# A change to a kernel

A Trainium2 kernel in raw Bass. Each change is traced through the code before it is run; then its result is given, and at the end why.

## The inputs

From the reference program:

~~~python
D_MODEL = 1024
BATCH = 1
SEQ = 256
DEPTH = 2
N_A_LAYERS = DEPTH // 2
N_B_LAYERS = DEPTH - N_A_LAYERS
CONV_WIDTH = 31
DIFF_HEADS = 8
DIFF_HEAD_DIM = 64
DIFF_V_DIM = 2 * DIFF_HEAD_DIM
ROT_DIM = DIFF_HEAD_DIM // 4
ROPE_THETA = 500000.0
Q_BLOCK = 128
MEM_TOKENS = 256
MEM_HEADS = 4
MEM_HEAD_DIM = D_MODEL // MEM_HEADS
FFN_HIDDEN = -(-(8 * D_MODEL) // (3 * 256)) * 256
RMS_EPS = 1e-6
LN_EPS = 1e-5
SUBLN_EPS = 1e-5
DEPTH_2 = 1
HEAD_DIM = 64
N_HEADS = D_MODEL // HEAD_DIM
NSA_HEADS = N_HEADS // 2
SWA_HEADS = N_HEADS - NSA_HEADS
NSA_KV = 2
NSA_GROUP = NSA_HEADS // NSA_KV
SWA_KV = 2
SWA_GROUP = SWA_HEADS // SWA_KV
MIX_WIDTH = (NSA_HEADS + SWA_HEADS) * HEAD_DIM
SWA_WINDOW = 128
NSA_WINDOW = 512
CMP_LEN = 32
CMP_STRIDE = 16
CMP_HIDDEN = 256
SLC_BLOCK = 64
SLC_TOPK = 16
NSA_BRANCHES = 3
BAND_QBLOCK = 128
SLC_QCHUNK = 64
D_FF = 2816
CONV_WIDTH_2 = 3
ROPE_THETA_2 = 10000.0
NEG = -1e30
BIG = 1e9
IN_WIDTH = int(sum(IN_SIZES))
def setup_inputs(seed=0):
    out = dict(first_inputs(seed))
    for name, value in second_inputs(seed + 1).items():
        if name != "x":
            out[name + "_2"] = value
    return out
def setup_inputs(seed=0):
    import zlib
    import numpy as np
    out = dict(_drawn_inputs(seed))
    spreads = {}
    factors = {'norm_mix': 3.047,
     'norm_mem': 8.0,
     'conv_b_pw1': 4.466,
     'conv_ln_b': 3.877,
     'kv_norm': 3.374,
     'diff_lambda_q1': 3.781,
     'diff_lambda_k1': 5.542,
     'diff_lambda_q2': 2.847,
     'diff_lambda_k2': 5.1,
     'diff_subln_g': 3.686,
     'swa_sinks_2': 4.062,
     'conv_b_2': 3.345}
    for name, (base, spread) in spreads.items():
        noise = np.random.default_rng([zlib.crc32(name.encode()), seed]).standard_normal(out[name].shape)
        drawn = base * np.exp(spread * noise) if base else spread * noise
        out[name] = __import__('jax').numpy.asarray(drawn.astype(out[name].dtype))
    for name, factor in factors.items():
        out[name] = (out[name] * factor).astype(out[name].dtype)
    return out
~~~

## The kernel

This version passes the check below. Parts that the changes do not touch are left out, as marked.

~~~python
import concourse.bass as bass
from concourse import mybir
from contextlib import ExitStack, contextmanager
import math
import numpy as np
F32 = mybir.dt.float32
F32R = mybir.dt.float32r
BF16 = mybir.dt.bfloat16
I32 = mybir.dt.int32
U32 = mybir.dt.uint32
ALU = mybir.AluOpType
ACT = mybir.ActivationFunctionType
AX_X = mybir.AxisListType.X
P = 128
# ... lines 15 to 17 left out
DC = D // P
FF = 2816
FC = FF // P
KC = 8
MB = 256
# ... lines 23 to 37 left out
PI_IN = 3.1415925
RMS_EPS, LN_EPS, SUBLN_EPS = 1e-6, 1e-5, 1e-5
CONV_ACT = (8, 4)
HALF = KC // 2
PLAN = [
    ("pw1", 8, 8), ("memk", 4, 4), ("memv", 8, 8), ("pw2", 4, 4),
    ("memq0", 4, 4), ("attn_mem0", 0, 4), ("memo0", 4, 4), ("gu0", 22, 22), ("down0", 12, 4),
    ("diffk", 4, 4), ("diffq", 4, 4), ("diffv", 4, 4), ("memk1", 4, 0), ("attn_diff", 0, 8), ("diffo", 4, 4),
    ("memq1", 4, 4), ("attn_mem1", 0, 4), ("memo1", 4, 4), ("gu1", 22, 22), ("down1", 12, 4),
    ("win", 8, 8), ("winv", 1, 1), ("cmp", 4, 0), ("wins", 1, 0), ("attn_nsa", 0, 8), ("wout", 4, 4),
    ("up2", 22, 22), ("down2", 12, 4),
]
WHOLE = ("memk", "memv", "memk1")
T0, G0, L0 = {}, {}, {}
_t = _g = _l = 0
for _name, _nt, _ng in PLAN:
    T0[_name], G0[_name], L0[_name] = _t, _g, _l
    _t, _g = _t + _nt, _g + _ng
    _l += 0 if _name in WHOLE else _nt
TILES, SPLIT = _t, _l
NTILES = {n: t for n, t, _ in PLAN}
WHOLE_TILES = [T0[_n] + _k for _n in WHOLE for _k in range(NTILES[_n])]
WHOLE0, WHOLE1 = T0["memk"], T0["memv"] + NTILES["memv"]
def split_before(t):
    return t - sum(w < t for w in WHOLE_TILES)
# ... lines 63 to 78 left out
class Chain:
    def __init__(self, eng, sem):
        self.eng, self.sem, self.base, self.k, self.i, self.per = eng, sem, 0, 0, None, 0
# ... lines 82 to 84 left out
    def mark(self, ins):
        ins.then_inc(self.sem, 1)
        self.k += 1
        return self.k
    def wait(self, k):
        at = self.base + k
        self.eng.wait_ge(self.sem, at if self.i is None else self.i * self.per + at)
# ... lines 92 to 115 left out
class Steps:
    def __init__(self, sem, steps):
        self.sem, self.first, self.n = sem, {}, dict(steps)
# ... lines 119 to 124 left out
def build(nc, weights, consts, x_in, mem_in, positions, out):
    ctx = ExitStack()
    with ctx:
        def sb(name, shape, dt=F32, where=ctx):
            return where.enter_context(nc.sbuf_tensor(name, shape, dt))
        def sem(name):
            return ctx.enter_context(nc.semaphore(name))
        raw = [sb(f"raw{j}", [P, KC, MB]) for j in range(2)]
        whi = [sb(f"whi{j}", [P, KC, MB], F32R) for j in range(2)]
        wlo = [sb(f"wlo{j}", [P, KC, MB], F32R) for j in range(2)]
# ... lines 135 to 141 left out
        H2hi, H2lo = H2[:, 0, :, :], H2[:, 1, :, :]
        MEM = sb("MEM", [P, DC, S])
# ... lines 144 to 155 left out
        ones = sb("ones", [P, P])
# ... lines 157 to 189 left out
        gain_rows = {"g_post2": MEM[:, 4:8, :], "g_fpost2": MEM[:, 0:4, :]}
# ... lines 191 to 193 left out
        acc = [ctx.enter_context(nc.psum_tensor(f"acc{j}", [P, 2, S], F32)) for j in range(2)]
        sc = ctx.enter_context(nc.psum_tensor("sc", [P, 4, 2 * S], F32))
        tp = ctx.enter_context(nc.psum_tensor("tp", [P, 2 * S], F32))
        st = ctx.enter_context(nc.psum_tensor("st", [P, 2 * S], F32))
        tap_sums = sc[:, 0, 0:S], sc[:, 1, 0:S]
        turned_of = [PT, MEM[:, 0:4, :].rearrange("p (b a) s -> p b (a s)", b=2)]
        halves = lambda bank: bank.rearrange("p (a b) -> p a b", a=2)
        late_part = {2: halves(sc[:, 2, :]), 3: halves(sc[:, 3, :])}
        out_sums = [halves(sc[:, 0, :]), halves(sc[:, 1, :]), acc[0][:, :, :], acc[1][:, :, :]]
        out_weights = [(whi[0], wlo[0]), (whi[1], wlo[1]), (Hhi, Hlo),
                       (KVr[:, 8:16, :], KVr[:, 24:32, :])]
        first_acc = tp[:, :].rearrange("p (a b) -> p a b", a=2)
        second_tp = acc[1][:, :, :].rearrange("p a b -> p (a b)")
        last_rows = [acc[1][:, 0, :], sc[:, 0, 0:S]]
        raw_loaded = [sem(f"raw_loaded{j}") for j in range(2)]
        cst_loaded, mem_loaded, pos_loaded = (sem(n) for n in ("cst_loaded", "mem_loaded", "pos_loaded"))
        x_loaded = [sem(f"x_loaded{p}") for p in range(4)]
        head_loaded, lo_head = sem("head_loaded"), sem("lo_head")
        ones_ready = sem("ones_ready")
        chunks_summed, ln_joined = sem("chunks_summed"), sem("ln_joined")
        part_done, part_taken, mix_out = sem("part_done"), sem("part_taken"), sem("mix_out")
        held_loaded = [sem(f"held_loaded{j}") for j in range(2)]
        hi_out, lo_dve = sem("hi_out"), sem("lo_dve")
        tile_done, acc_free = sem("tile_done"), sem("acc_free")
        s_given, s_taken, s_sq, s_h = sem("given"), sem("taken"), sem("sq_ready"), sem("h_ready")
        stat_ready, rt_ready, spread_ready, st_used = (sem(n) for n in ("stat_ready", "rt_ready", "spread_ready", "st_used"))
        gain_loaded, first_tap, late_free = sem("gain_loaded"), sem("first_tap"), sem("late_free")
        tokens_ready, hid_turned, hid_copied = sem("tokens_ready"), sem("hid_turned"), sem("hid_copied")
        s_done, nb_ready, exp_done, p_ready = sem("s_done"), sem("nb_ready"), sem("exp_done"), sem("p_ready")
        t_done, pt_ready, pv_done = sem("t_done"), sem("pt_ready"), sem("pv_done")
        rot_used, turned_zero = sem("rot_used"), sem("turned_zero")
        partner_in = [sem(f"partner_in{j}") for j in range(3)]
        consts_ready, conv_done, hid_ready, cmp_mm, cmp_ready = (sem(n) for n in ("consts_ready", "conv_done", "hid_ready", "cmp_mm", "cmp_ready"))
        x_final, out_done, u_ready = sem("x_final"), sem("out_done"), sem("u_ready")
        squares_summed, pairs_joined = sem("squares_summed"), sem("pairs_joined")
        rows_scaled = sem("rows_scaled")
        rows_loaded, x_turned, h_turned = sem("rows_loaded"), sem("x_turned"), sem("h_turned")
        prod_ready, prod_used, conv_share = sem("prod_ready"), sem("prod_used"), sem("conv_share")
        dve_chain, act_chain, pool_chain = sem("dve_chain"), sem("act_chain"), sem("pool_chain")
# ... lines 233 to 238 left out
        sq = Steps(s_sq, [("mix0", 4), ("ln", 4), ("pw2", 4), ("memo0", 4), ("down0", 4), ("attn_diff", 8), ("diffo", 4),
                          ("memo1", 4), ("down1", 4), ("attn_nsa", 8), ("wout", 4), ("post", 4), ("down2", 5)])
# ... lines 241 to 252 left out
        ROT0 = {"diffk": 0, "diffq": 4, "win": 8}
        ROTS = {"diffk": 4, "diffq": 4, "win": 7}
        ROT_SLOT = {"diffk": 8, "diffq": 0, "win": 0}
        APART = {"diffk": 8, "diffq": 8, "win": 2}
        KC_SLOT, Q_SLOT, KS_SLOT, KW_SLOT, KSW_SLOT, VC_SLOT = 0, 2, 10, 11, 12, 14
# ... lines 258 to 260 left out
        def mem_units(layer):
            units = []
            for h in range(MEM_HEADS):
# ... lines 264 to 271 left out
                for e in range(2):
                    u["PV"] += [((slice(0, P), e * S, S), MKV[:, kv + kt, e * P:(e + 1) * P],
# ... lines 274 to 332 left out
        def tiles_done(name):
            return T0[name] + NTILES[name]
        block = ctx.enter_context(nc.Block())
        @block.sync
        def _(sp):
# ... lines 338 to 340 left out
            tile_of = lambda t: weights[t].rearrange("p (k m) -> p k m", k=KC)
            for p in range(4):
                sp.dma_start(X[:, 2 * p:2 * p + 2, :], cols(x_in)[:, 2 * p:2 * p + 2, :]).then_inc(x_loaded[p], 16)
            sp.dma_start(raw[0][:, 0:HALF, :], tile_of(0)[:, 0:HALF, :]).then_inc(head_loaded, 16)
            sp.dma_start(raw[0][:, HALF:KC, :], tile_of(0)[:, HALF:KC, :]).then_inc(raw_loaded[0], 16)
            sp.dma_start(raw[1][:, :, :], tile_of(1)).then_inc(raw_loaded[1], 16)
            sp.dma_start(cst[:, gains:NCONST], consts[:, gains:NCONST]).then_inc(cst_loaded, 16)
            sp.dma_start(PT[:, 0, 0:S].bitcast(I32), positions.partition_broadcast(P)).then_inc(pos_loaded, 16)
            def load(i, j):
                t = tile_of(2 * i + j) if isinstance(i, int) else \
                    weights[bass.ds(2 * i + j, 1)].rearrange("o p (k m) -> p (o k) m", k=KC)
                sp.dma_start(raw[j][:, :, :], t).then_inc(raw_loaded[j], 16)
            def behind_split(first, end, done=1):
                with sp.Fori(first // 2 + done, end // 2 + 1) as i:
                    for j in range(2):
                        sp.wait_ge(lo_dve, 2 * i + (j - 1 - (first - split_before(first))))
                        load(i, j)
            def behind_whole(first, end):
                with sp.Fori(first // 2 + 1, end // 2 + 1) as i:
                    for j in range(2):
                        sp.wait_ge(tile_done, 2 * i + (j - 1))
                        load(i, j)
            late = T0["memk1"]
# ... lines 364 to 366 left out
            sp.dma_start(MEM[:, :, :], cols(mem_in)).then_inc(mem_loaded, 16)
            behind_split(0, WHOLE0, 2)
            sp.wait_ge(tile_done, T0["pw1"] + 8)
            for j in range(2):
                sp.dma_start(held[j][:, :, :], tile_of(T0["memv"] + 6 + j)).then_inc(held_loaded[j], 16)
            behind_whole(WHOLE0, WHOLE1 - 4)
            for j in range(2):
                sp.wait_ge(tile_done, T0["memv"] + 4 + j + 1)
                sp.sem_inc(raw_loaded[j], 16)
                load(WHOLE1 // 2, j)
            behind_split(WHOLE1, late - 2)
            sp.wait_ge(tile_done, T0["diffq"] + 4)
            sp.dma_start(MEM[:, :, :], cols(mem_in)).then_inc(mem_loaded, 16)
            behind_split(late - 2, late)
            behind_whole(late, late + 4)
            behind_split(late + 4, TILES - 2)
            for tt in range(NT):
                for half in range(2):
                    sp.wait_ge(x_final, 2 * tt + half + 1)
                    sp.dma_start(out[tt * P:(tt + 1) * P, half * 2 * S:(half + 1) * 2 * S].rearrange("p (a b) -> p a b", a=2),
                                 M2[:, 4 * tt + 2 * half:4 * tt + 2 * half + 2, :]).then_inc(out_done, 16)
            sp.wait_ge(out_done, 4 * 16)
        @block.gpsimd
        def _(pool):
            pc = Chain(pool, pool_chain)
            def sum_squares(name):
                q = SQF if name == "pre2" else SQ
# ... lines 394 to 419 left out
        @block.tensor
        def _(pe):
            ident = C("ident")
            def three(dst, w, wl, x, xl, first, last):
                pe.matmul(dst, w, x, start=first, stop=False)
                pe.matmul(dst, w, xl, start=False, stop=False)
                return pe.matmul(dst, wl, x, start=False, stop=last)
            def tile_in(t):
                pe.wait_ge(lo_dve, t + 1)
            def late_keys(k, part):
                if part == 0:
                    pe.wait_ge(mem_loaded, 2 * 16)
                    pe.wait_ge(raw_loaded[k % 2], 16 * ((T0["memk1"] + k) // 2 + 1))
                    if k:
                        pe.wait_ge(late_free, k)
                m = part // 2
                for c in range(4 * (part % 2), 4 * (part % 2) + 4):
                    mm = pe.matmul(acc[1][:, m, :], raw[k % 2][:, c, m * P:(m + 1) * P], MEM[:, c, :],
                                   start=c == 0, stop=c == KC - 1)
                if part == 3:
                    mm.then_inc(tile_done, 1)
            def whole(j, name, i, per, k, turned=False, src=None, between=None):
                t = T0[name] + k
                if src is None:
                    pe.wait_ge(raw_loaded[j], 16 * (per // 2) * i + 16 * (t // 2 + 1))
                else:
                    pe.wait_ge(held_loaded[j], 16)
                src = raw[j] if src is None else src
                pe.wait_ge(acc_free, per * i + (G0[name] + k + 1))
                for m in range(2):
                    o = slice(m * P, (m + 1) * P)
                    if m and between:
                        between()
                    for c in range(KC):
                        w, x = src[:, c, :], MEM[:, c, :]
                        mm = pe.matmul(acc[j][:, m, :], x[:, o] if turned else w[:, o], w if turned else x,
                                       start=c == 0, stop=c == KC - 1)
                mm.then_inc(tile_done, 1)
            def columns(j, xhi, xlo, m, ks=range(KC), turned=False, first=True, last=True, to=None):
                o = slice(m * P, (m + 1) * P)
                for k in ks:
                    w, wl, x, xl = whi[j][:, k, :], wlo[j][:, k, :], xhi[:, k, :], xlo[:, k, :]
                    a, z = first and k == ks[0], last and k == ks[-1]
                    dst = (acc[j] if to is None else to)[:, m, :]
                    if turned:
                        mm = three(dst, x[:, o], xl[:, o], w, wl, a, z)
                    else:
                        mm = three(dst, w[:, o], wl[:, o], x, xl, a, z)
                return mm
            def stage(name, xhi, xlo, turned=False, source=None, norm_name=None, before_pair=None):
                start = 0
                to = first_acc if norm_name else None
                if source is not None:
# ... lines 473 to 475 left out
                    else:
                        tile_in(L0[name])
                    if not norm_name:
                        pe.wait_ge(acc_free, G0[name] + 1)
                    if h.n[source] == 4:
                        for p in range(4):
# ... lines 482 to 484 left out
                            if name == "pw1" and p == 2:
                                tile_in(L0[name])
                            for m in range(2):
                                mm = columns(0, xhi, xlo, m, range(2 * p, 2 * p + 2), first=p == m == 0, last=p == 3 and m == 1, to=to)
                    else:
                        pe.wait_ge(s_h, h.at(source))
                        for m in range(2):
                            mm = columns(0, xhi, xlo, m, to=to)
                    mm.then_inc(tile_done, 1)
# ... lines 494 to 504 left out
                    pe.wait_ge(acc_free, G0[name] + 2)
                    columns(1, xhi, xlo, 0)
                    columns(1, xhi, xlo, 1).then_inc(tile_done, 1)
# ... lines 508 to 513 left out
                for begin, end in spans:
                  if begin == end:
                      continue
                  with loop(pe, end, begin) as i:
                    for j in range(2):
                        tile_in(2 * i + (L0[name] + j))
                        pe.wait_ge(acc_free, 2 * i + (G0[name] + j + (0 if norm_name and begin == 1 and j == 0 else 1)))
                        for m in range(2):
                            mm = columns(j, xhi, xlo, m, turned=turned)
                        mm.then_inc(tile_done, 1)
            def down(name, source, turned=False):
                def group(i, g, follow=False):
                    pe.wait_ge(acc_free, 2 * i + (G0[name] + g + 1))
                    for part in range(3):
# ... lines 528 to 544 left out
                        mm.then_inc(tile_done, 1)
# ... lines 546 to 557 left out
            def to_tokens(name):
                pe.wait_ge(st_used, N0[name] + 1)
                pe.wait_ge(acc_free, G0[{"attn1": "diffk", "pre2": "win"}[name]] + 3)
# ... lines 561 to 618 left out
            def attention(name, steps={}, between={}, between_step=None):
# ... lines 620 to 622 left out
                for s in range(len(units) + 3):
                    if s in steps:
                        steps[s]()
                    if s < len(units):
# ... lines 627 to 633 left out
                        for m, (products, masks) in enumerate(u.get("S", ())):
                            dst = sc[:, 2 * (n % 2) + m, :]
# ... lines 636 to 638 left out
                        for m, (products, masks) in enumerate(u.get("S", ())):
                            dst = sc[:, 2 * (n % 2) + m, :]
# ... lines 641 to 644 left out
                    if 2 <= s < len(units) + 2:
# ... lines 646 to 660 left out
                        for m, c0, w, to in u.get("T", ()):
                            mm = pe.transpose(tp[0:w, to:to + P], E[:, n % 3, m, c0:c0 + w], ident)
                        mm.then_inc(t_done, 1)
                    if s >= 3 and units[s - 3]["kind"] != "cmp":
                        u, n = units[s - 3], u0 + s - 3
                        g = G0[name] + u["group"]
                        pe.wait_ge(pt_ready, n + 1)
                        pe.wait_ge(acc_free, g + (1 if "mem" in name else 2))
                        if u["kind"] == "nsa":
                            mm = nsa_values(u, n)
                        for (rows, c0, w), v, (kn, p0, pw), first, last in u.get("PV", ()):
                            dst = acc[g % 2 if "mem" in name else 0][:, :, :].rearrange("p a b -> p (a b)")
                            mm = pe.matmul(dst[rows, c0:c0 + w], v, PT[0:kn, n % 2, p0:p0 + pw], start=first, stop=last)
                        mm.then_inc(pv_done, 1)
                    if s in between:
                        between_step(*between[s])
                    while summed < 8 and s >= ends[summed] + 7 and (name == "attn_diff" or s == 18):
                        group_stats(name, summed)
                        summed += 1
                while summed < 8:
                    group_stats(name, summed)
                    summed += 1
            def meanwhile(n):
                for _ in range(n):
                    pe.matmul(sc[:, 3, 0:P], ones[:, :], ones[:, :], start=True, stop=True)
            pe.wait_ge(ones_ready, 1)
            meanwhile(32)
            stage("pw1", Hhi, Hlo, source="x0", norm_name="mix0")
            pe.wait_ge(mem_loaded, 16)
            with loop(pe, 2) as i:
                for j in range(2):
                    whole(j, "memk", i, 2, j)
            def value_tile(k, between=None):
                whole(k % 2, "memv", 0, 8, k, turned=True, src=held[k % 2] if k >= 6 else None, between=between)
            def ln_mean():
                pe.wait_ge(st_used, N0["ln_mu"])
                pe.wait_ge(chunks_summed, 1)
                pe.matmul(st[:, 0:S], ones[:, :], chunk_sum, start=True, stop=True).then_inc(stat_ready, 1)
# ... lines 699 to 708 left out
            for layer, before in ((0, "pw2"), (1, "diffo")):
                stage(f"memq{layer}", Hhi, Hlo, source=before, norm_name=f"mem{layer}")
                pe.wait_ge(acc_free, G0[f"attn_mem{layer}"] + 2)
                attention(f"attn_mem{layer}")
# ... lines 713 to 718 left out
                stage("diffq", H2hi, H2lo)
                to_tokens("attn1")
                stage("diffv", Hhi, Hlo, turned=True)
                pe.wait_ge(acc_free, G0["attn_diff"] + 2)
                pe.wait_ge(rot_used, ROT0["win"])
                attention("attn_diff", between={0: (0, 0), 1: (0, 1), 2: (0, 2), 3: (0, 3), 5: (1, 0), 7: (1, 1), 9: (1, 2), 11: (1, 3),
                                                13: (2, 0), 15: (2, 1), 17: (2, 2), 18: (2, 3)},
                          between_step=late_keys)
                for part in range(4):
                    late_keys(3, part)
                pe.wait_ge(late_free, 4)
                spread("sub", [(2 * hd + tt, sc[:, hd // 2, (hd % 2) * S + tt * P:][:, 0:P])
# ... lines 731 to 734 left out
            tile_in(L0["winv"])
            pe.wait_ge(acc_free, G0["winv"] + 1)
            for m in range(2):
                mm = columns(0, Hhi, Hlo, m, turned=True)
            mm.then_inc(tile_done, 1)
            def hidden_part(n):
                kv, j = n // 2, (T0["cmp"] + n) % 2
# ... lines 742 to 750 left out
                mm.then_inc(tile_done, 1)
            def sparse_values(m):
# ... lines 753 to 756 left out
                if m:
                    mm.then_inc(tile_done, 1)
# ... lines 759 to 780 left out
            def heads_part(t, heads, dst, ms=range(2)):
                hi, lo = out_weights[t]
                tile_in(L0["wout"] + t)
                for k, c in enumerate(heads):
                    for m in ms:
                        o = slice(m * P, (m + 1) * P)
                        mm = three(dst[:, m - ms[0], :], Ohi[:, c, o], Olo[:, c, o], hi[:, c, :], lo[:, c, :],
# ... lines 788 to 802 left out
            def nsa_part(t):
                if t < 2:
                    pe.wait_ge(exp_done, LAST_UNIT + 1)
                elif t == 2:
                    pe.wait_ge(acc_free, G0["wout"] + 2)
# ... lines 808 to 811 left out
                heads_part(t, (0, 1, 2, 3), out_sums[t]).then_inc(tile_done, 1)
            pe.wait_ge(acc_free, G0["attn_nsa"] + 2)
            attention("attn_nsa", {5: turn_hidden, 7: compressed, 8: lambda: pe.wait_ge(cmp_ready, 1),
# ... lines 815 to 818 left out
            def turn_x(p):
                if p < 2:
                    pe.wait_ge(acc_free, G0["wout"] + p + 3)
                else:
                    pe.wait_ge(part_taken, p + 3)
                for tt in range(NT):
                    for k in range(2):
                        mm = pe.transpose(sc[:, p, tt * S + k * P:][:, 0:P], X[:, 2 * p + k, tt * P:(tt + 1) * P], ident)
                mm.then_inc(x_turned, 1)
            def turn_sum(p):
                pe.wait_ge(s_given, given.at("post", p + 1))
                for k in range(2):
                    for tt in range(NT):
                        mm = pe.transpose(sc[:, p, k * S + tt * P:][:, 0:P], MG[:, 4 * tt + p, k * P:(k + 1) * P], ident)
                mm.then_inc(h_turned, 1)
            def sums_turned(p):
                if p == 0:
                    turn_sum(0)
                if p < 3:
                    turn_sum(p + 1)
            nsa_part(0)
            pe.wait_ge(pt_ready, LAST_UNIT + 1)
            for t in range(1, 4):
                nsa_part(t)
            for p in range(4):
                turn_x(p)
            stage("up2", Hhi, Hlo, source="post", norm_name="fpre2", before_pair=sums_turned)
            down("down2", "up2", turned=True)
        @block.scalar
        def _(act):
            ac = Chain(act, act_chain)
            def split(load, j, done=None, between=None):
                act.wait_ge(raw_loaded[j], load)
                if done is not None:
                    act.wait_ge(tile_done, done)
                act.activation(whi[j][:, 0:HALF, :], raw[j][:, 0:HALF, :], ACT.Copy).then_inc(hi_out, 1)
                if between:
                    between()
                act.activation(whi[j][:, HALF:KC, :], raw[j][:, HALF:KC, :], ACT.Copy).then_inc(hi_out, 1)
            def out_weight_half(t, half):
                tt = T0["wout"] + t
                k = slice(half * HALF, (half + 1) * HALF)
                if not half:
                    act.wait_ge(raw_loaded[t % 2], 16 * (tt // 2 + 1))
                    act.wait_ge(tile_done, T0["wins"] + 1)
                act.activation(out_weights[t][0][:, k, :], raw[t % 2][:, k, :], ACT.Copy).then_inc(hi_out, 1)
            def ahead(name, i, per, k, last=False, between=None):
                t = T0[name] + k
                if not last and not (isinstance(i, int) and per * i + t + 2 in WHOLE_TILES):
                    split(16 * (per // 2) * i + 16 * (t // 2 + 2), (T0[name] + k) % 2, per * i + (t + 1), between)
            def acc_out(name, g):
                act.wait_ge(acc_free, g + (G0[name] + 3))
            def hi_scaled(dst, src, gain, g0):
                for c in range(2):
                    ins = act.activation(dst[:, c, :], src[:, c, :], ACT.Copy, scale=gain(g0 + c))
# ... lines 874 to 878 left out
            def square_sums(name, k, srcs):
                if k == 0 and name != "post2":
                    act.wait_ge(s_sq, sq.at({"fpre2": "wout", "fpost2": "post"}[name]))
# ... lines 882 to 884 left out
            def last_down():
                for t in range(4):
# ... lines 887 to 889 left out
                    if t < 3:
                        act.wait_ge(rows_scaled, t + 1)
                        square_sums("fpost2", t, [acc[t % 2][:, tt, :] for tt in range(NT)])
# ... lines 893 to 895 left out
                    act.wait_ge(tile_done, T0["down2"] + 3 * t + 3)
# ... lines 897 to 923 left out
                                weights(ks[-1:])
            def plain(name):
                turns = NTILES[name] // 2
                for i in range(turns):
                    for j in range(2):
                        rotated = 2 * i + j < ROTS.get(name, 0)
                        if rotated:
                            as_it_is(name, 2 * i + j)
                        ahead(name, i, 2, j)
                        if rotated:
                            partners(name, 2 * i + j)
            def as_it_is(name, k):
                at = ROT_SLOT[name] + 2 * k
                act.wait_ge(tile_done, T0[name] + k + 1)
                src = first_acc if k == 0 and name != "diffq" else acc[k % 2][:, :, :]
                act.activation(A[:, at:at + 2, :], src, ACT.Copy).then_inc(acc_free, 1)
            def partners(name, k):
                n, at, every = ROT0[name] + k, ROT_SLOT[name] + 2 * k, APART[name]
                act.wait_ge(acc_free, G0[name] + k + 3)
                if n == 0:
                    act.wait_ge(turned_zero, 1)
                if n >= 3:
                    act.wait_ge(rot_used, n - 2)
                for half in range(2):
                    act.dma_start(E[half::every, n % 3, :, :], A[1 - half::every, at:at + 2, :]).then_inc(partner_in[n % 3], 16)
            def late_keys(k):
                act.wait_ge(tile_done, T0["memk1"] + k + 1)
                act.activation(pair(MKV, DC + 2 * k), acc[1][:, :, :], ACT.Copy).then_inc(late_free, 1)
            def ffn(name, func):
                conv = name == "up2"
                src = E[:, 1, :, :] if conv else TU[:, :, 2:2 + S]
                def hidden(i):
                    act.wait_ge(s_given, 2 * i + given.at(name, 2) if conv else i + given.at(name, 1))
                    act.activation(pair(FH, 2 * i), src, ACT.Copy).then_inc(s_taken, 1)
                def tap(i, j, src):
                    def first():
                        acc_out(name, 2 * i + j)
                        for c in range(2):
                            w = cst[:, bass.ds(12 * i + (C0["cw2"][0] + 6 * j + 3 * c), 1)]
                            ins = act.activation(E[:, j, c, :], src[:, c, 0:S], ACT.Copy, scale=w)
# ... lines 964 to 985 left out
            def attention(name, steps={}):
                units, u0 = ATTN[name], U0[name]
                def copy_probabilities(u, n):
                    act.wait_ge(t_done, n + 1)
                    if u["kind"] == "nsa":
                        act.wait_ge(pv_done, values_done(n - 2))
                        for b, bank in enumerate((tp[:, :], second_tp)):
                            to, frm = (t.rearrange("p (m k) -> p m k", m=2)[:, :, 0:u["keys"]] for t in (turned_of[n % 2][:, b, :], bank))
# ... lines 994 to 996 left out
                    if u["kind"] == "cmp":
                        act.activation(CT, tp[:, :], ACT.Copy).then_inc(pt_ready, 1)
# ... lines 999 to 1006 left out
                    act.activation(a, b, ACT.Copy).then_inc(pt_ready, 1)
                for s in range(len(units) + 5):
# ... lines 1009 to 1037 left out
                    if s >= 5 and units[s - 5]["last"]:
                        g = units[s - 5]["group"]
                        acc_out(name, g)
                        if "mem" in name:
                            act.activation(Ohi[:, 2 * g:2 * g + 2, :], A[:, 2 * g:2 * g + 2, :], ACT.Copy).then_inc(s_taken, 1)
                        else:
                            slot = units[s - 5]["slot"]
                            to = slot - (Q_SLOT if name == "attn_nsa" else 0)
                            if name == "attn_nsa":
                                act.activation(Ohi[:, to, :], A[:, slot, :], ACT.Copy, scale=C("g_out2", to, 1)).then_inc(s_taken, 1)
                            act.activation(SQ[:, to, :], A[:, slot, :], ACT.Square).then_inc(s_sq, 1)
# ... lines 1049 to 1054 left out
            act.activation(whi[0][:, 0:HALF, :], raw[0][:, 0:HALF, :], ACT.Copy).then_inc(hi_out, 1)
            act.wait_ge(raw_loaded[0], 16)
            act.activation(whi[0][:, HALF:KC, :], raw[0][:, HALF:KC, :], ACT.Copy).then_inc(hi_out, 1)
# ... lines 1058 to 1101 left out
            act.wait_ge(acc_free, G0["memk"] + 2)
            def key_tile(k):
                act.wait_ge(tile_done, T0["memk"] + k + 1)
                act.activation(pair(MKV, 2 * k), acc[k % 2][:, :, :], ACT.Copy).then_inc(acc_free, 1)
            def value_tile(k):
                act.wait_ge(tile_done, T0["memv"] + k + 1)
                act.activation(pair(MKV, 2 * DC + 2 * k), acc[k % 2][:, :, :], ACT.Copy).then_inc(acc_free, 1)
# ... lines 1109 to 1127 left out
            pw2 = 16 * (T0["pw2"] // 2 + 1)
# ... lines 1129 to 1135 left out
            for p in range(4):
# ... lines 1137 to 1139 left out
                act.activation(Ohi[:, 2 * p:2 * p + 2, :], SQ[:, 2 * p:2 * p + 2, :], ACT.Copy).then_inc(s_taken, 1)
# ... lines 1141 to 1149 left out
            for layer in range(2):
                plain(f"memq{layer}")
                attention(f"attn_mem{layer}")
                residual(f"memo{layer}", 2, [(Hhi, f"g_ffn{layer}")])
                ffn(f"gu{layer}", ACT.Silu)
                if layer == 1:
                    break
                residual("down0", 6, [(Hhi, "g_kv"), (H2hi, "g_mix1")])
                plain("diffk")
                plain("diffq")
                plain("diffv")
                attention("attn_diff", {5: lambda: late_keys(0), 12: lambda: late_keys(1)})
                late_keys(2)
                ahead("memk1", 0, 4, 2)
                late_keys(3)
                gain_row("g_post2")
                for p in range(4):
                    act.wait_ge(s_given, given.at("sub", p + 1))
                    act.activation(Ohi[:, 2 * p:2 * p + 2, :], A[:, 2 * p:2 * p + 2, :], ACT.Copy,
                                   scale=gsub[:, 0:1]).then_inc(s_taken, 1)
                ahead("memk1", 0, 4, 3)
                residual("diffo", 2, [(Hhi, "g_mem1")])
            residual("down1", 6, [(Hhi, "g_both")])
            plain("win")
            def window_blocks(kv):
                act.wait_ge(s_given, given.at("z", kv + 1))
                act.activation(FHf[:, 2 * kv * 480:(2 * kv + 1) * 480], ZT, ACT.Copy).then_inc(s_taken, 1)
# ... lines 1177 to 1188 left out
            def last_weights():
                for half in range(2):
                    out_weight_half(3, half)
            def piece(n):
                act.wait_ge(part_done, n + 1)
                act.activation(M2[:, 4 * (n % 2) + n // 2, :], st[:, S:2 * S], ACT.Copy).then_inc(part_taken, 1)
            attention("attn_nsa", {1: first_blocks_done, 2: lambda: ahead("cmp", 0, 4, 1), 3: lambda: ahead("cmp", 0, 4, 2),
# ... lines 1196 to 1198 left out
            up = 16 * (T0["up2"] // 2 + 1)
            act.activation(ske[:, 0, 0:1], gsub[:, 0:1], ACT.Gelu_apprx_tanh)
            for t in (2, 3):
                act.wait_ge(part_done, t + 3)
                act.activation(M2[:, t::4, :], late_part[t], ACT.Copy).then_inc(part_taken, 1)
            split(up, 0, T0["wout"] + 1)
            for t in range(4):
                acc_out("wout", t)
                square_sums("post2", t, [M2[:, 4 * tt + t, :] for tt in range(NT)])
                if t == 1:
                    split(up, 1, T0["wout"] + 2)
            for p in range(5):
                if p < 4:
                    act.wait_ge(h_turned, p + 1)
                    hi_scaled(pair(Hhi, 2 * p), halves(sc[:, p, :]), gcol("g_fpre2"), 2 * p).then_inc(s_taken, 1)
# ... lines 1214 to 1219 left out
        def _(dve):
# ... lines 1221 to 1223 left out
            def lower(j, after, between=None, head=False):
# ... lines 1225 to 1232 left out
                dve.tensor_tensor(out=wlo[j][:, HALF:KC, :], in0=raw[j][:, HALF:KC, :], in1=f(whi[j][:, HALF:KC, :]),
                                  op=ALU.subtract).then_inc(lo_dve, 1)
            def out_weight_half(t, half):
                k = slice(half * HALF, (half + 1) * HALF)
                dve.wait_ge(hi_out, 2 * split_before(T0["wout"] + t) + half + 1)
# ... lines 1238 to 1241 left out
            def ahead(name, i, per, k, last=False, between=None):
                t = T0[name] + k + 2
                if not last and not (isinstance(i, int) and per * i + t in WHOLE_TILES):
                    lower((T0[name] + k) % 2, 2 * per * i + 2 * (split_before(t) + 1), between)
            def tile(name, i, per, k):
                dve.wait_ge(tile_done, per * i + (T0[name] + k + 1))
# ... lines 1248 to 1253 left out
            def out_acc(ins):
                ins.then_inc(acc_free, 1)
# ... lines 1256 to 1308 left out
            def last_down():
                dve.wait_ge(rows_loaded, 2 * 16)
                for t in range(4):
# ... lines 1312 to 1322 left out
                    dve.tensor_tensor(out=M2[:, t::4, :], in0=acc[t % 2][:, :, :], in1=gain_row("g_fpost2", t), op=ALU.mult)                        .then_inc(rows_scaled, 1)
# ... lines 1324 to 1326 left out
                    dve.sem_inc(acc_free, 1)
                    if t == 1:
                        ahead("down2", i, 6, ks[-1])
            def residual(name, per, outs):
                for start, stop in [(0, 2)]:
                    with loop(dve, stop, start) as i:
                        for g in range(2):
# ... lines 1334 to 1340 left out
                            if name == "pw2":
                                dve.scalar_tensor_tensor(out=pair(X, c)[:, 0, :], in0=acc[g][:, 0, :], scalar=col("b_pw2", c),
                                                         in1=pair(X, c)[:, 0, :], op0=ALU.add, op1=ALU.add)
                                dve.scalar_tensor_tensor(out=pair(X, c)[:, 1, :], in0=acc[g][:, 1, :], scalar=col("b_pw2", c + 1),
                                                         in1=pair(X, c)[:, 1, :], op0=ALU.add, op1=ALU.add).then_inc(acc_free, 1)
                            else:
                                dve.tensor_tensor(out=pair(X, c), in0=acc[g][:, :, :], in1=pair(X, c), op=ALU.add)\
                                    .then_inc(acc_free, 1)
                            if not g:
                                weights(ks[-1:])
                            if outs:
                                dve.wait_ge(acc_free, 2 * i + (G0[name] + g + 3))
# ... lines 1353 to 1413 left out
            def hidden_rest(name, i, src):
                dve.wait_ge(s_taken, 2 * i + taken.at(name, 2))
                dve.tensor_tensor(out=pair(FL, 2 * i), in0=src, in1=f(pair(FH, 2 * i)), op=ALU.subtract).then_inc(s_h, 1)
            def ffn(name, norm_name):
                up = TU[:, :, 2:2 + S]
                for start, stop in first_turn(11, norm_name):
                    with loop(dve, stop, start) as i:
# ... lines 1421 to 1426 left out
                        dve.wait_ge(acc_free, 2 * i + (G0[name] + 4))
# ... lines 1428 to 1504 left out
            def attention(name, steps={}):
# ... lines 1506 to 1515 left out
                def out_rest(s):
                    if name == "attn_nsa" and 6 <= s and units[s - 6]["last"]:
                        g, slot = units[s - 6]["group"], units[s - 6]["slot"]
                        to = slot - Q_SLOT
                        dve.wait_ge(s_taken, taken.at("outn", g + 1))
                        dve.scalar_tensor_tensor(out=Olo[:, to, :], in0=A[:, slot, :], scalar=C("g_out2", to, 1),
                                                 in1=f(Ohi[:, to, :]), op0=ALU.mult, op1=ALU.subtract).then_inc(s_h, 1)
                for s in range(len(units) + 6):
# ... lines 1524 to 1529 left out
                    if s < len(units) and units[s]["kind"] == "cmp":
# ... lines 1531 to 1535 left out
                        dve.tensor_tensor(out=EC[:, :, :, 0:NCMP], in0=scores,
                                          in1=mx_c[:, :, :].unsqueeze(3).broadcast_to((P, 2, 8, NCMP)), op=ALU.subtract).then_inc(nb_ready, 1)
# ... lines 1538 to 1585 left out
                    if "mem" in name and s >= 6:
                        g = units[s - 6]["group"]
                        dve.wait_ge(s_taken, taken.at(name, g + 1))
                        dve.tensor_tensor(out=Olo[:, 2 * g:2 * g + 2, :], in0=A[:, 2 * g:2 * g + 2, :],
                                          in1=f(Ohi[:, 2 * g:2 * g + 2, :]), op=ALU.subtract).then_inc(s_h, 1)
            dve.memset(ones[:, :], 1.0).then_inc(ones_ready, 1)
# ... lines 1592 to 1598 left out
            dve.sem_inc(acc_free, 2)
# ... lines 1600 to 1639 left out
            def gated(i):
                dve.wait_ge(acc_free, G0["pw1"] + 2 * i + 4)
# ... lines 1642 to 1684 left out
            link(dve.tensor_tensor(out=lam[:, 0:1], in0=lam[:, 3:4], in1=lam[:, 2:3], op=ALU.subtract))
# ... lines 1686 to 1699 left out
            ahead("memv", 0, 8, 6)
# ... lines 1701 to 1703 left out
            def ln_rest(p):
                dve.wait_ge(s_taken, taken.at("ln", p + 1))
                dve.tensor_tensor(out=Olo[:, 2 * p:2 * p + 2, :], in0=SQ[:, 2 * p:2 * p + 2, :],
                                  in1=f(Ohi[:, 2 * p:2 * p + 2, :]), op=ALU.subtract).then_inc(s_h, 1)
            ln_rest(0)
            ahead("memv", 0, 8, 7, between=lambda: ln_rest(1))
# ... lines 1710 to 1723 left out
            dve.wait_ge(acc_free, G0["pw2"] + 2)
# ... lines 1725 to 1727 left out
                link(dve.tensor_copy(rt[:, RT[name], 0:NT], st[:, 0:NT]))
            def values(name, dst, norm_name):
                to_tokens(norm_name)
                for start, stop in ((0, 1), (1, 2)):
                    with loop(dve, stop, start) as i:
                        for j in range(2):
                            tile(name, i, 2, j)
                            for tt in range(NT):
                                ins = dve.tensor_scalar(dst(i, j, tt), acc[j][:, tt, :], rt[:, RT[norm_name], tt:tt + 1], None, op0=ALU.mult)
                            out_acc(ins)
                            ahead(name, i, 2, j)
            def slot(t, c):
                return t[:, bass.ds(c, 1), :].rearrange("p o s -> p (o s)") if not isinstance(c, int) else t[:, c, :]
            for layer in range(2):
                project(f"memq{layer}", A, f"mem{layer}")
                dve.wait_ge(acc_free, G0[f"attn_mem{layer}"] + 2)
                attention(f"attn_mem{layer}")
                residual(f"memo{layer}", 2, [(Hhi, Hlo, f"g_ffn{layer}")])
                ffn(f"gu{layer}", f"ffn{layer}")
                if layer == 1:
                    break
                residual("down0", 6, [(Hhi, Hlo, "g_kv"), (H2hi, H2lo, "g_mix1")])
                ahead("diffk", 0, 4, 0)
                norm("attn1")
                tables("diffk")
                ahead("diffk", 0, 4, 1)
                rotate("diffk", 0)
                rotate("diffk", 1)
                projected("diffk", 2)
                projected("diffk", 3)
                for k in range(4):
                    projected("diffq", k)
                dve.wait_ge(acc_free, G0["diffv"] + 2)
                values("diffv", lambda i, j, tt: slot(MKV, 4 * i + (2 * DC + 2 * j + tt)), "attn1")
                attention("attn_diff")
                norm_columns("sub", 16, P, SUBLN_EPS)
                ahead("memk1", 0, 4, 2)
                dve.wait_ge(spread_ready, IN_COLUMNS.index("sub") + 1)
                dve.wait_ge(acc_free, G0["attn_diff"] + 8 + 2)
                for p in range(4):
                    q = A[:, 2 * p:2 * p + 2, :]
                    dve.tensor_tensor(out=q, in0=sc[:, p, :].rearrange("p (a b) -> p a b", a=2), in1=q, op=ALU.mult).then_inc(s_given, 1)
                for p in range(4):
                    dve.wait_ge(s_taken, taken.at("sub", p + 1))
                    q = slice(2 * p, 2 * p + 2)
                    dve.scalar_tensor_tensor(out=Olo[:, q, :], in0=A[:, q, :], scalar=gsub[:, 0:1], in1=f(Ohi[:, q, :]),
                                             op0=ALU.mult, op1=ALU.subtract).then_inc(s_h, 1)
                ahead("memk1", 0, 4, 3)
# ... lines 1776 to 1789 left out
            dve.wait_ge(acc_free, G0["win"] + 7 + 2)
            out_acc(dve.tensor_tensor(out=A[:, VC_SLOT:VC_SLOT + 2, :], in0=acc[1][:, :, :], in1=both(R[:, :]), op=ALU.mult))
            def window_blocks(kv):
                if kv:
                    dve.wait_ge(s_h, h.at("z", kv))
                    dve.wait_ge(acc_free, G0["win"] + 8 + 2)
# ... lines 1796 to 1798 left out
                for half in range(2):
                    rows = slice(64 * half, 64 * half + 64)
                    for jh in range(2):
                        at = (VC_SLOT if kv else KC_SLOT) * S + half + 16 * jh
# ... lines 1803 to 1807 left out
            def window_rest(kv):
                dve.wait_ge(s_given, given.at("z", kv + 1))
                dve.wait_ge(s_taken, taken.at(f"z{kv}"))
                dve.tensor_tensor(out=FHf[:, (2 * kv + 1) * 480:(2 * kv + 2) * 480], in0=ZT,
                                  in1=f(FHf[:, 2 * kv * 480:(2 * kv + 1) * 480]), op=ALU.subtract).then_inc(s_h, 1)
# ... lines 1813 to 1829 left out
            def hidden_out(kv):
                tile("cmp", 0, 4, 2 * kv + 1)
                dve.tensor_copy(TG[0:ROWS, kv, 2:2 + S], acc[1][0:ROWS, 0, :]).then_inc(mix_out, 1)
                ahead("cmp", 0, 4, kv + 1)
            def step7():
                tile("wins", 0, 1, 0)
                values_out(0, acc[1]).then_inc(mix_out, 1)
# ... lines 1837 to 1869 left out
            def lower_half(j, half, n):
                k = slice(half * HALF, (half + 1) * HALF)
                dve.wait_ge(hi_out, 2 * (split_before(T0["up2"]) + n) + half + 1)
# ... lines 1873 to 1875 left out
            for t in range(4):
                tile("wout", 0, 4, t)
# ... lines 1878 to 1882 left out
                ins.then_inc(acc_free, 1)
                dve.wait_ge(acc_free, G0["wout"] + t + 3)
# ... lines 1885 to 1899 left out
            def lows(p):
                dve.wait_ge(s_taken, taken.at("post", p + 1))
                lo_scaled(pair(Hlo, 2 * p), halves(sc[:, p, :]), pair(Hhi, 2 * p), "g_fpre2", 2 * p).then_inc(s_h, 1)
# ... lines 1903 to 2052 left out
~~~

## The check

Each version is built for the chip and then run in the instruction-level simulator with its race detector on. The run must end, and the outputs must be finite and agree with the reference within bounds. A version can fail by a data race, a semaphore race, a deadlock, NaN or inf, wrong values, a read of memory that it has not written, or a refusal by the build. The simulator fills memory that was never written with NaN and refuses most reads of bytes that still belong to an earlier tile.

## Change 1, to the kernel above

~~~diff
--- before.py
+++ after.py
@@ -47,7 +47,7 @@
     ("win", 8, 8), ("winv", 1, 1), ("cmp", 4, 0), ("wins", 1, 0), ("attn_nsa", 0, 8), ("wout", 4, 4),
     ("up2", 22, 22), ("down2", 12, 4),
 ]
-WHOLE = ("memk", "memv", "memk1")
+WHOLE = ("memk", "memv")
 T0, G0, L0 = {}, {}, {}
 _t = _g = _l = 0
 for _name, _nt, _ng in PLAN:
@@ -217,6 +217,7 @@
         tile_done, acc_free = sem("tile_done"), sem("acc_free")
         s_given, s_taken, s_sq, s_h = sem("given"), sem("taken"), sem("sq_ready"), sem("h_ready")
         stat_ready, rt_ready, spread_ready, st_used = (sem(n) for n in ("stat_ready", "rt_ready", "spread_ready", "st_used"))
+        mem_high, mem_low = sem("mem_high"), sem("mem_low")
         gain_loaded, first_tap, late_free = sem("gain_loaded"), sem("first_tap"), sem("late_free")
         tokens_ready, hid_turned, hid_copied = sem("tokens_ready"), sem("hid_turned"), sem("hid_copied")
         s_done, nb_ready, exp_done, p_ready = sem("s_done"), sem("nb_ready"), sem("exp_done"), sem("p_ready")
@@ -377,9 +378,7 @@
             behind_split(WHOLE1, late - 2)
             sp.wait_ge(tile_done, T0["diffq"] + 4)
             sp.dma_start(MEM[:, :, :], cols(mem_in)).then_inc(mem_loaded, 16)
-            behind_split(late - 2, late)
-            behind_whole(late, late + 4)
-            behind_split(late + 4, TILES - 2)
+            behind_split(late - 2, TILES - 2)
             for tt in range(NT):
                 for half in range(2):
                     sp.wait_ge(x_final, 2 * tt + half + 1)
@@ -428,14 +427,15 @@
                 pe.wait_ge(lo_dve, t + 1)
             def late_keys(k, part):
                 if part == 0:
-                    pe.wait_ge(mem_loaded, 2 * 16)
-                    pe.wait_ge(raw_loaded[k % 2], 16 * ((T0["memk1"] + k) // 2 + 1))
+                    pe.wait_ge(mem_low, 2)
+                    tile_in(L0["memk1"] + k)
                     if k:
                         pe.wait_ge(late_free, k)
                 m = part // 2
+                o = slice(m * P, (m + 1) * P)
                 for c in range(4 * (part % 2), 4 * (part % 2) + 4):
-                    mm = pe.matmul(acc[1][:, m, :], raw[k % 2][:, c, m * P:(m + 1) * P], MEM[:, c, :],
-                                   start=c == 0, stop=c == KC - 1)
+                    mm = three(acc[1][:, m, :], whi[k % 2][:, c, o], wlo[k % 2][:, c, o], H2hi[:, c, :], H2lo[:, c, :],
+                               c == 0, c == KC - 1)
                 if part == 3:
                     mm.then_inc(tile_done, 1)
             def whole(j, name, i, per, k, turned=False, src=None, between=None):
@@ -932,6 +932,14 @@
                         ahead(name, i, 2, j)
                         if rotated:
                             partners(name, 2 * i + j)
+                        if name == "diffv" and 2 * i + j == 2:
+                            memory_highs()
+            def memory_highs():
+                act.wait_ge(mem_loaded, 2 * 16)
+                act.wait_ge(tile_done, T0["diffq"] + 4)
+                for half in range(2):
+                    c = slice(4 * half, 4 * half + 4)
+                    act.activation(H2hi[:, c, :], MEM[:, c, :], ACT.Copy).then_inc(mem_high, 1)
             def as_it_is(name, k):
                 at = ROT_SLOT[name] + 2 * k
                 act.wait_ge(tile_done, T0[name] + k + 1)
@@ -1158,7 +1166,10 @@
                 plain("diffk")
                 plain("diffq")
                 plain("diffv")
-                attention("attn_diff", {5: lambda: late_keys(0), 12: lambda: late_keys(1)})
+                def keys_and_next(k):
+                    late_keys(k)
+                    ahead("memk1", 0, 4, k)
+                attention("attn_diff", {5: lambda: keys_and_next(0), 12: lambda: keys_and_next(1)})
                 late_keys(2)
                 ahead("memk1", 0, 4, 2)
                 late_keys(3)
@@ -1736,6 +1747,13 @@
                                 ins = dve.tensor_scalar(dst(i, j, tt), acc[j][:, tt, :], rt[:, RT[norm_name], tt:tt + 1], None, op0=ALU.mult)
                             out_acc(ins)
                             ahead(name, i, 2, j)
+                            if i == 1 and j == 0:
+                                memory_lows()
+            def memory_lows():
+                for half in range(2):
+                    c = slice(4 * half, 4 * half + 4)
+                    dve.wait_ge(mem_high, half + 1)
+                    dve.tensor_tensor(out=H2lo[:, c, :], in0=MEM[:, c, :], in1=f(H2hi[:, c, :]), op=ALU.subtract).then_inc(mem_low, 1)
             def slot(t, c):
                 return t[:, bass.ds(c, 1), :].rearrange("p o s -> p (o s)") if not isinstance(c, int) else t[:, c, :]
             for layer in range(2):
@@ -1759,7 +1777,7 @@
                     projected("diffq", k)
                 dve.wait_ge(acc_free, G0["diffv"] + 2)
                 values("diffv", lambda i, j, tt: slot(MKV, 4 * i + (2 * DC + 2 * j + tt)), "attn1")
-                attention("attn_diff")
+                attention("attn_diff", {6: lambda: ahead("memk1", 0, 4, 0), 13: lambda: ahead("memk1", 0, 4, 1)})
                 norm_columns("sub", 16, P, SUBLN_EPS)
                 ahead("memk1", 0, 4, 2)
                 dve.wait_ge(spread_ready, IN_COLUMNS.index("sub") + 1)
~~~

### Trace

1. The hunks in order.
 - `WHOLE` drops `"memk1"`, which moves `L0`, `split_before` and `WHOLE_TILES`.
 - New semaphores `mem_high` and `mem_low`.
 - sync: three load loops become `behind_split(late - 2, TILES - 2)`.
 - tensor `late_keys`: reads `whi/wlo[k % 2]` and `H2hi/H2lo` instead of `raw` and `MEM`; output still `acc[1]`.
 - scalar `plain`: calls `memory_highs` (MEM to H2hi) on diffv at 2.
 - scalar: `keys_and_next` adds `ahead("memk1", 0, 4, k)` at steps 5 and 12.
 - vector `values`: calls `memory_lows` (MEM minus H2hi to H2lo).
 - vector: attn_diff steps 6 and 13 lower the next tiles.

2. Tile numbers. Summing PLAN gives memk 8, memv 12, pw2 20, diffq 70, diffv 74, memk1 78, diffo 82, TILES 180. There are now 12 whole tiles, 8 to 19, so `split_before(78)` = 66 and `L0["memk1"]` = 66. Tile t above 19 is lowered when `lo_dve` reaches t − 11: 67 for tile 78, 70 for tile 81.

3. Loads. `behind_split(76, 178)` runs i from 39 to 89, covering tiles 78 to 179 with no gap after tile 77. Its wait is `2 * i + (j - 1 - 12)`. For tile 78 that is 65, tile 76 lowered; for 80 it is 67, tile 78 lowered; for the last, 179, it is 166, tile 177 lowered (177 − 11). Each slot's previous tile is consumed before the DMA. The removed `behind_whole` waits on `tile_done` guarded direct reads of `raw` by the tensor engine; those reads are gone.

4. Are tiles 78 and 79 split by both engines? In scalar `plain("diffv")`, i = 1, j = 0 gives `16 * 1 + 16 * (74 // 2 + 2)` = 640, the 40th load of raw[0], which is tile 78; `tile_done` 77 frees whi[0] from tile 76. At j = 1 the tile is 79 with `tile_done` 78. Vector `values` calls the matching `ahead`, lowering at `hi_out` 2·(66+1) = 134. Both skips tested the same `WHOLE_TILES`, so both open together.

5. Is `i == 1` true in `values`, where i comes from `loop(dve, stop, start)`? The body of `loop` is left out. However, the old code had to skip tile 78 here through `isinstance(i, int)`, because scalar `plain` with Python integers skipped it. A register i would have made the vector engine wait for a split never issued at that point. Thus the one-trip loop yields an integer, and `memory_lows` is emitted once, at 1, 0.

6. Tiles 80 and 81. Scalar `ahead("memk1", 0, 4, 0)` waits raw_loaded[0] at 16·41 = 656, which is tile 80, and `tile_done` 79, meaning late key tile 0 is done with whi[0] and wlo[0]. Vector `lower` waits `hi_out` up to 2·(68+1) = 138. For k = 1: raw_loaded[1] 656, `tile_done` 80, `hi_out` 140. The existing calls for k = 2 and 3 give 142 and 144. The order 78 to 83 is identical on both engines, and the wlo overwrite inherits the tensor wait through `hi_out`.

7. Who owns H2 at that time? `stage("diffq", H2hi, H2lo)` reads it; diffv reads Hhi. `memory_highs` waits `tile_done` 70+4 = 74, so diffq's reads have completed, as has the older lower pass that diffq waited for. It also waits `mem_loaded` 32, the second MEM load. `memory_lows` waits `mem_high` 1 then 2, which carries both orderings. H2's allocation line is left out; no printed line writes H2 between here and the last late key tile.

8. The tensor reads. `late_keys` part 0 waits `mem_low` 2 and `lo_dve` 67 + k. `mem_low` 2 means both halves of H2lo, and through `mem_high` both halves of H2hi. Shapes: whi column slice [128,128], H2hi slice [128,256], output acc[1][:, m, :], the same form as `columns`. The start flag rises only at c = 0 of each m; m = 1's start clears the bank's bits as the Trainium skill's PSUM page says, but m = 0's group has ended by then, so its data stay.

9. MEM afterwards. `gain_row("g_post2")` targets MEM[:, 4:8, :] after `late_keys(3)` on scalar. That waits `tile_done` 82, hence tensor work behind `mem_low` 2, hence the vector reads of MEM. The dropped tensor reads of MEM need no guard.

10. Can values and attention lock? The vector engine at diffv 1,0 waits tile 76, then the split of 78, then `mem_high`. Scalar does `ahead` and then `memory_highs` in that order, depending only on tile 76, diffq and DMAs. The tensor engine reaches attention with diffv already issued. No cycle here.

11. Do the new vector waits at steps 6 and 13 close a cycle? Step 6 needs scalar step 5, which needs tile 78, issued by tensor at s = 3. That needs unit 0 transposed and copied. The vector work on unit 0 precedes step 6. Step 13 needs scalar step 12, which needs tile 79 at tensor s = 11. There PV for unit 8 waits for the previous output group, unit 7. Its scalar square belongs to s − 5 = 7, step 12, so the vector output for unit 7 should lie by step 12, before the new wait. The exact vector lines are left out, so this margin is tight but consistent.

12. Later late keys. Tensor 13 needs `lo_dve` 69 (vector step 6) and `late_free` 2 (scalar step 12). After the loop, k = 3 needs `lo_dve` 70 (step 13) and `late_free` 3, issued by scalar after its attention. The sync loads for 82 and 83 need 69 and 70. Everything advances.

13. Operands. Scalar writes of whi and H2hi and vector subtractions into SBUF match existing forms; F32R operands match `three`. H2lo holds the residual, so the three products keep the precision used by the other projections. New semaphores count from zero with one producer each.

14. Forecast: no fault follows from the printed lines. The riskiest new access is the write of H2hi over diffq's input, closed by `act.wait_ge(tile_done, T0["diffq"] + 4)`; the residual doubt is vector step 13 against its left-out body. The version should pass.

Verdict before the run: it passes the check (chance of passing: 84 in 100).

### Result

The version read memory that it had not written, or went out of bounds.

~~~text
RuntimeError: Attempt to read data for sbuf tensor MEM (id: 19) accessed memory that's potentially conflicting with
  - H2 (line 129, 
~~~

## Trying a fix

The message names a refused read of `MEM` whose bytes conflict with `H2`; it is cut after `line 129`, so reader and further owners are not shown. Change 1 writes `H2hi` from `MEM`, and `memory_lows` then reads `MEM` again. The second `mem_in` load, held until `T0["diffq"] + 4`, points to an overlap: `H2` likely reuses `MEM`'s bytes, its first half likely coinciding with `MEM`. Writing `H2hi[:, 0:4, :]` then takes the bytes that the vector engine subtracts from. The patch gives the split two separate 8 KiB F32R buffers while `MEM` lives. `Hhi` and `Hlo` fit: diffv is their last reader before `residual("diffo", ...)` writes them again. They become free at `tile_done` 78, so both passes must move to diffv's last tile. `H2hi` and `H2lo` are both replaced in `late_keys`, `memory_highs` and `memory_lows`, and no other printed line of the change touches `H2`.

~~~diff
--- before.py
+++ after.py
@@ -435,5 +435,5 @@
                 o = slice(m * P, (m + 1) * P)
                 for c in range(4 * (part % 2), 4 * (part % 2) + 4):
-                    mm = three(acc[1][:, m, :], whi[k % 2][:, c, o], wlo[k % 2][:, c, o], H2hi[:, c, :], H2lo[:, c, :],
+                    mm = three(acc[1][:, m, :], whi[k % 2][:, c, o], wlo[k % 2][:, c, o], Hhi[:, c, :], Hlo[:, c, :],
                                c == 0, c == KC - 1)
                 if part == 3:
@@ -933,12 +933,12 @@
                         if rotated:
                             partners(name, 2 * i + j)
-                        if name == "diffv" and 2 * i + j == 2:
+                        if name == "diffv" and 2 * i + j == 3:
                             memory_highs()
             def memory_highs():
                 act.wait_ge(mem_loaded, 2 * 16)
-                act.wait_ge(tile_done, T0["diffq"] + 4)
+                act.wait_ge(tile_done, T0["diffv"] + 4)
                 for half in range(2):
                     c = slice(4 * half, 4 * half + 4)
-                    act.activation(H2hi[:, c, :], MEM[:, c, :], ACT.Copy).then_inc(mem_high, 1)
+                    act.activation(Hhi[:, c, :], MEM[:, c, :], ACT.Copy).then_inc(mem_high, 1)
             def as_it_is(name, k):
                 at = ROT_SLOT[name] + 2 * k
@@ -1748,5 +1748,5 @@
                             out_acc(ins)
                             ahead(name, i, 2, j)
-                            if i == 1 and j == 0:
+                            if i == 1 and j == 1:
                                 memory_lows()
             def memory_lows():
@@ -1754,5 +1754,5 @@
                     c = slice(4 * half, 4 * half + 4)
                     dve.wait_ge(mem_high, half + 1)
-                    dve.tensor_tensor(out=H2lo[:, c, :], in0=MEM[:, c, :], in1=f(H2hi[:, c, :]), op=ALU.subtract).then_inc(mem_low, 1)
+                    dve.tensor_tensor(out=Hlo[:, c, :], in0=MEM[:, c, :], in1=f(Hhi[:, c, :]), op=ALU.subtract).then_inc(mem_low, 1)
             def slot(t, c):
                 return t[:, bass.ds(c, 1), :].rearrange("p o s -> p (o s)") if not isinstance(c, int) else t[:, c, :]
~~~

`MEM` stays whole through both subtractions, because the splits now land in `Hhi` and `Hlo`. The wait for `tile_done` 78 orders the writes behind diffv's reads, and `mem_high` and `mem_low` carry that order on. No allocation or count changes. The risks are a left-out attention buffer that aliases `Hhi` or `Hlo`, though their use as output weights beside attention speaks against it, and the first try's unprinted vector steps 6 and 13. A pass is more likely than not. Chance of passing: 80 in 100.

The patched version passed the check.

The run confirms that the split passes once it is written to `Hhi` and `Hlo`. The offset between `MEM` and `H2`, guessed in the try from left-out lines, stays unproven, and the patched version was not run on a chip. The cut message does not show which engine's read of `MEM` was refused either, so the vector read that the try names is also a guess. The patch cures the fault and keeps the change's three products. It gives up the split's overlap with diffv's last tile; no run tested the later placement apart from the new buffers.

## Why change 1 failed

The rule is the check's own: it refuses most reads of bytes that another tensor holds. Before the change, the sync engine's wait `tile_done, T0["diffq"] + 4` and the reload behind it handed the shared bytes to MEM, and no printed line wrote H2 after that. The new waits order the accesses correctly; they cannot keep two contents in the same bytes.

On a chip the refused read would likely return H2's bytes. If the H2hi slices lie exactly over MEM's, `MEM - H2hi` is zero and the low part is lost; at another offset other data may be lost. Not run.

The trace in hindsight. Step 7 went wrong in taking H2 as free because "no printed line writes H2 between here and the last late key tile." It noted that the allocation was left out, but looked for H2 only under its own name and assumed that it had private bytes.

The printed clues were these. The same `cols(mem_in)` is loaded into MEM a second time, although the printed uses of MEM for other data come later, in `gain_rows` and `turned_of`. The reload waits for diffq, which reads `H2hi, H2lo` and not MEM. `def sb(name, shape, dt=F32, where=ctx)` also allows a tensor a different lifetime from the kernel's. Together they make a shared area the natural reading.

Step 9 looked only at the later `gain_row` write, and missed that the new MEM reads needed protection from the new H2 writes. Step 14 called the H2hi write closed by the diffq wait, which orders diffq's reads but preserves nothing of MEM. The tile and load counts in steps 2 and 3 hold. The waits that step 11 left in doubt are unchanged in the patched version, which ran to its end.

To carry over. When a change copies between two long-lived buffers, ask why the passing code reloads one only after the other's last reader. Such a wait can mean that they share bytes, and then a semaphore between the copy's steps does not keep the source intact.
